# A change to a kernel

A Trainium2 kernel in Tile for eight cores. Each change is traced through the code before it is run; then its result is given, and at the end why.

## The inputs

From the reference program:

~~~python
D_MODEL = 1024
BATCH = 1
SEQ = 1024
DEPTH = 1
N_HEADS = 8
QK_NOPE_DIM = 64
QK_ROPE_DIM = 32
QK_DIM = QK_NOPE_DIM + QK_ROPE_DIM
V_DIM = 64
Q_LORA = 256
KV_LORA = 256
ROPE_THETA = 10000.0
Q_BLOCK = 128
F_GROUPS = 4
F_GROUP_DIM = 128
F_DIM = F_GROUPS * F_GROUP_DIM
N_BRANCH = 2
IN_DIM = Q_LORA + KV_LORA + QK_ROPE_DIM + F_DIM + N_BRANCH * D_MODEL
SPLITS = (Q_LORA, Q_LORA + KV_LORA, Q_LORA + KV_LORA + QK_ROPE_DIM, Q_LORA + KV_LORA + QK_ROPE_DIM + F_DIM)
PEER_HEADS = 8
PEER_NKEYS = 128
PEER_EXPERTS = PEER_NKEYS * PEER_NKEYS
PEER_QDIM = 256
PEER_HALF = PEER_QDIM // 2
PEER_TOPK = 16
PEER_CHUNK = 128
DN_ALPHA = (2.0 * DEPTH) ** 0.25
DN_BETA = (8.0 * DEPTH) ** -0.25
LN_EPS = 1e-5
RMS_EPS = 1e-6
kernel_name = "hybrid_mla_fnet_peer_deepnorm_encoder"
_drawn_inputs = setup_float32
def setup_float32(seed: int = 0) -> dict:
    key = jax.random.key(0)
    ks = jax.random.split(key, 24)
    f32 = jnp.float32
    def nrm(k, shape, scale):
        return jax.random.normal(k, shape, f32) * scale
    L = DEPTH
    return {
        'x': nrm(ks[0], (BATCH, SEQ, D_MODEL), 1.0),
        'ln0_g': 1.0 + nrm(ks[1], (D_MODEL,), 0.02),
        'ln0_b': nrm(ks[2], (D_MODEL,), 0.02),
        'w_in': nrm(ks[3], (L, D_MODEL, IN_DIM), D_MODEL ** -0.5),
        'b_in': nrm(ks[4], (L, IN_DIM), 0.02),
        'q_norm_g': 1.0 + nrm(ks[5], (L, Q_LORA), 0.02),
        'kv_norm_g': 1.0 + nrm(ks[6], (L, KV_LORA), 0.02),
        'w_uq': nrm(ks[7], (L, Q_LORA, N_HEADS * QK_DIM), Q_LORA ** -0.5),
        'w_uk': nrm(ks[8], (L, KV_LORA, N_HEADS * QK_NOPE_DIM), KV_LORA ** -0.5),
        'w_uv': nrm(ks[9], (L, KV_LORA, N_HEADS * V_DIM), DN_BETA * KV_LORA ** -0.5),
        'w_o_attn': nrm(ks[10], (L, N_HEADS * V_DIM, D_MODEL), (N_HEADS * V_DIM) ** -0.5),
        'w_fourier': nrm(ks[11], (L, F_DIM, D_MODEL), DN_BETA * F_DIM ** -0.5),
        'w_out': nrm(ks[12], (L, D_MODEL, D_MODEL), DN_BETA * D_MODEL ** -0.5),
        'b_out': nrm(ks[13], (L, D_MODEL), 0.02),
        'ln1_g': 1.0 + nrm(ks[14], (L, D_MODEL), 0.02),
        'ln1_b': nrm(ks[15], (L, D_MODEL), 0.02),
        'peer_w_q': nrm(ks[16], (L, D_MODEL, PEER_HEADS * PEER_QDIM), D_MODEL ** -0.5),
        'peer_keys': nrm(ks[17], (L, PEER_HEADS, 2, PEER_NKEYS, PEER_HALF), PEER_HALF ** -0.5),
        'peer_w_u': nrm(ks[18], (L, PEER_EXPERTS, D_MODEL), D_MODEL ** -0.5),
        'peer_w_v': nrm(ks[19], (L, PEER_EXPERTS, D_MODEL), DN_BETA),
        'ln2_g': 1.0 + nrm(ks[20], (L, D_MODEL), 0.02),
        'ln2_b': nrm(ks[21], (L, D_MODEL), 0.02),
    }
def setup_float32(seed=0):
    import zlib
    import numpy as np
    out = dict(_drawn_inputs(seed))
    spreads = {}
    factors = {'b_in': 3.416, 'q_norm_g': 8.0, 'kv_norm_g': 8.0, 'ln2_g': 2.958, 'ln2_b': 2.748}
    for name, (base, spread) in spreads.items():
        noise = np.random.default_rng([zlib.crc32(name.encode()), seed]).standard_normal(out[name].shape)
        drawn = base * np.exp(spread * noise) if base else spread * noise
        out[name] = __import__('jax').numpy.asarray(drawn.astype(out[name].dtype))
    for name, factor in factors.items():
        out[name] = (out[name] * factor).astype(out[name].dtype)
    return out
def setup_inputs():
    return {k: jnp.asarray(v).astype(jnp.bfloat16) for k, v in setup_float32(0).items()}
~~~

## The kernel

This version passes the check below. Parts that the changes do not touch are left out, as marked.

~~~python
import math
import ml_dtypes
import numpy as np
import concourse.bass as bass
import concourse.tile as tile
from concourse import mybir
from concourse.kernels.custom_comms.mesh import (
    tile_mesh_allgather_device,
    tile_mesh_alltoall_device,
    tile_mesh_reducescatter_device,
)
BF = mybir.dt.bfloat16
F32 = mybir.dt.float32
HF = mybir.dt.float16
I32 = mybir.dt.int32
ALU = mybir.AluOpType
ACT = mybir.ActivationFunctionType
AX = mybir.AxisListType
GROUPS = [list(range(8))]
WORLD = ("core_a", "core_b", "hbm")
ALPHA = 2.0 ** 0.25
LN_EPS = 1e-5
RMS_EPS = 1e-6
PAIRS = [(i, j) for i in range(16) for j in range(16) if (i + 1) * (j + 1) <= 16]
NC_ = len(PAIRS)
def input_shard_spec():
    return {
        "x": (None, WORLD, None),
        "peer_w_q": (None, None, WORLD),
        "peer_keys": (None, WORLD, None, None, None),
        "peer_w_u": (None, WORLD, None),
        "peer_w_v": (None, WORLD, None),
    }
# ... lines 34 to 62 left out
def kernel(tc, ins, outs):
    nc = tc.nc
    out = outs[0]
    dft_s, small, identb_np, rope, ints = _tables()
    t_dft = nc.inline_tensor(dft_s, name="tab_dft")
    t_small = nc.inline_tensor(small, name="tab_small")
    t_identb = nc.inline_tensor(identb_np, name="tab_identb")
# ... lines 70 to 72 left out
    t_ints = nc.inline_tensor(ints, name="tab_ints")
    pid = nc.sync.partition_id()
    V, S, G, T = nc.vector, nc.scalar, nc.gpsimd, nc.tensor
    def rowb(name):
        ap = ins[name]
        ap = ap[0, :] if len(ap.shape) == 2 else ap[:]
        return ap.partition_broadcast(128)
    def after(dma, first):
        tc.add_manual_dep(dma.ins, first.ins.name,
                          mybir.DependencyInfo(mybir.DependencyClass.Sync, mybir.DependencyReason.DATA), reason="issue order")
    with (
        tc.sbuf_pool(name="per", bufs=1) as per,
        tc.psum_pool(name="ps", bufs=1) as psp,
    ):
        def one(name):
            return psp.tile([128, 512], F32, name=name, tag="one", bufs=8)
        def oneh(name, dt=HF):
            return psp.tile([128, 1024], dt, name=name, tag="one", bufs=8)
        early_cm = tc.sbuf_pool(name="early", bufs=1)
        early = early_cm.__enter__()
        x_sb = early.tile([128, 1024], BF, name="x_sb", tag="x_sb")
        nc.sync.dma_start(x_sb[:], ins["x"][0, :, :])
        gb8 = early.tile([16, 128], BF, name="gb8")
        for i, name in enumerate(("ln0_g", "ln0_b")):
            nc.scalar.dma_start(gb8[8 * i:8 * i + 8], ins[name][:].rearrange("(k p) -> k p", k=8))
        rows2 = early.tile([1, 3, 1024], BF, name="rows2")
        b_in = early.tile([1, 3104], BF, name="b_in")
        qrow = early.tile([1, 512], BF, name="qrow")
        def row(dst, name, q=nc.scalar):
            ap = ins[name]
            q.dma_start(dst, ap[:, :] if len(ap.shape) == 2 else ap[:].unsqueeze(0))
        row(b_in[:], "b_in")
        row(qrow[:, 256:512], "kv_norm_g")
        w_in = ins["w_in"][0].rearrange("(k p) c -> p k c", p=128)
        csm = per.tile([128, 7, 128], HF, name="csm")
        nc.sync.dma_start(csm[:, 0:3], t_small[:, 0:384].rearrange("p (a b) -> p a b", a=3))
        ident = csm[:, 0, :]
        wa = early.tile([128, 8, 1056], BF, name="wa", tag="RA", bufs=1)
        nc.sync.dma_start(wa[:, :, 256:544], w_in[:, :, 256:544])
        nc.sync.dma_start(wa[:, :, 0:256], w_in[:, :, 0:256])
        w_ukv = early.tile([128, 2, 2, 512], BF, name="w_ukv", tag="w_ukv")
        w_uk, w_uv = w_ukv[:, 0], w_ukv[:, 1]
        nc.sync.dma_start(w_uk, ins["w_uk"][0].rearrange("(k p) c -> p k c", p=128))
        row(qrow[:, 0:256], "q_norm_g", nc.sync)
        rp = early.tile([128, 64], F32, name="rp")
        nc.sync.dma_start(rp[:], t_rope[bass.ds(pid * 128, 128), :])
        nc.sync.dma_start(w_uv, ins["w_uv"][0].rearrange("(k p) c -> p k c", p=128))
        w_uq = early.tile([128, 2, 768], BF, name="w_uq")
        nc.sync.dma_start(w_uq[:], ins["w_uq"][0].rearrange("(k p) c -> p k c", p=128))
        nc.sync.dma_start(wa[:, :, 544:1056], w_in[:, :, 544:1056])
        row(rows2[:, 0, :], "ln1_g", nc.sync)
        row(rows2[:, 1, :], "ln1_b", nc.sync)
        wg = per.tile([128, 8, 2048], BF, name="wg", tag="W1")
        row(rows2[:, 2, :], "b_out", nc.sync)
        identb = per.tile([128, 128], BF, name="identb")
        nc.sync.dma_start(identb[:], t_identb[:, :])
        b4 = early.tile([4, 2, 128], BF, name="b4")
        nc.sync.dma_start(b4[:], ins["ln1_b"][0].rearrange("(n k p) -> k n p", n=2, k=4))
        pick = early.tile([4, 512], BF, name="pick")
# ... lines 132 to 134 left out
        zt = early.tile([128, 512], HF, name="zt")
        V.memset(zt[:], 0.0)
        ones_row = per.tile([1, 128], BF, name="ones_row")
        V.memset(ones_row[:], 1.0)
        twos_row = per.tile([1, 128], HF, name="twos_row")
        V.memset(twos_row[:], 2.0 / ALPHA)
        neghalf = per.tile([128, 1], F32, name="neghalf")
        V.memset(neghalf[:], -0.5)
        epst = per.tile([128, 1], F32, name="epst")
        V.memset(epst[:], LN_EPS)
        krp = early.tile([128, 128], HF, name="krp", tag="krp")
        G.memset(krp[:], 0.0)
        G.memset(krp[:, 96:97], 1.0)
        send_v = early.tile([128, 8, 65], HF, name="send_v")
        G.memset(send_v[:, :, 64:65], 1.0)
        def rstd_of(pool, var_ap, eps, name, mul=None):
            t1 = pool.tile([128, 1], F32, name=name + "_v", bufs=1)
            if mul is None:
                V.tensor_scalar(t1[:], var_ap, eps, None, ALU.add)
            else:
                V.tensor_scalar(t1[:], var_ap, mul, eps, ALU.mult, ALU.add)
            t2 = pool.tile([128, 1], F32, name=name + "_r", bufs=1)
            G.tensor_tensor(t2[:], t1[:], neghalf[:], ALU.pow)
            return t2
        def norm_stats(pool, src, name, p=slice(0, 128)):
            st = pool.tile([128, 2, 6], F32, name=name + "_st", bufs=1)
            V.bn_stats(st[p, 0, :], src[p, 0:512])
            V.bn_stats(st[p, 1, :], src[p, 512:1024])
            mv = pool.tile([128, 2], F32, name=name + "_mv", bufs=1)
            V.bn_aggr(mv[p], st[p].rearrange("p a b -> p (a b)"))
            return mv
        def warm_up(n):
            w = one("warm")
            for _ in range(n):
                T.matmul(w[:], zt[:, 0:128], zt[:], start=True, stop=True)
        order_cm = tc.manual_schedule(engines={mybir.EngineType.PE, mybir.EngineType.DVE, mybir.EngineType.Activation})
        order_cm.__enter__()
        def turn_normed(pt, b4_, n, src, dg):
            T.matmul(pt[:], b4_[:, n, :], pick[:], start=True, stop=False)
            for k in range(4 * n, 4 * n + 4):
                T.matmul(pt[:, (k % 4) * 128:(k % 4 + 1) * 128], src[:, k * 128:(k + 1) * 128], dg[:], start=False, stop=(k % 4 == 3))
        ones = early.tile([128, 128], HF, name="ones")
        G.memset(ones[:], 1.0)
        dg0 = early.tile([128, 5, 128], HF, name="dg0", tag="xn")
        warm_up(9)
        gbp = one("gbp")
        T.matmul(gbp[:, 0:16], gb8[:], ident[0:16, 0:16], start=True, stop=True)
        warm_up(3)
        mv0 = norm_stats(early, x_sb, "ln0")
        rs0 = rstd_of(early, mv0[:, 1:2], LN_EPS, "ln0")
        nm0 = early.tile([128, 1], F32, name="nm0")
        V.tensor_scalar(nm0[:], mv0[:, 0:1], -1.0, None, ALU.mult)
        gbT = early.tile([128, 16], F32, name="gbT")
        V.tensor_copy(gbT[:], gbp[:, 0:16])
        V.tensor_scalar(dg0[:, 0], ident, rs0[:], None, ALU.mult)
        V.tensor_scalar(dg0[:, 1], ident, nm0[:], rs0[:], ALU.mult, ALU.mult)
        hT = early.tile([128, 8, 128], HF, name="hT", tag="hT")
        for n in range(2):
            pt = one("hT_ps")
            for j in range(4):
                k = 4 * n + j
                T.matmul(pt[:, j * 128:(j + 1) * 128], x_sb[:, k * 128:(k + 1) * 128], dg0[:, 0], start=True, stop=False)
                T.matmul(pt[:, j * 128:(j + 1) * 128], ones[:], dg0[:, 1], start=False, stop=True)
            for j in range(4):
                k = 4 * n + j
                if n:
                    V.tensor_scalar(hT[:, k, :], pt[:, j * 128:(j + 1) * 128], gbT[:, k:k + 1], gbT[:, 8 + k:9 + k], ALU.mult, ALU.add)
                else:
                    S.activation(hT[:, k, :], pt[:, j * 128:(j + 1) * 128], ACT.Identity, bias=gbT[:, 8 + k:9 + k], scale=gbT[:, k:k + 1])
        warm_up(1)
        id2 = early.tile([128, 128], HF, name="id2")
        G.tensor_tensor(id2[:], ident, ident, ALU.add)
        def proj(ps, w, c0, n, b0_):
            T.matmul(ps, ones_row[:], b_in[:, b0_:b0_ + n], start=True, stop=False)
            for k in (0, 4, 1, 5, 2, 6, 3, 7):
                T.matmul(ps, hT[:, k, :], w[:, k, c0:c0 + n], start=False, stop=(k == 7))
        send_k = early.tile([128, 8, 128], HF, name="send_k")
        KT = early.tile([128, 8, 1024], HF, name="KT")
        p_kv = one("p_kv")
        proj(p_kv[:, 0:288], wa, 256, 288, 256)
        p_qg = one("p_qg")
        T.matmul(p_qg[:], ones_row[:], qrow[:], start=True, stop=True)
        qg = early.tile([128, 512], BF, name="qg")
        ss = early.tile([128, 2], F32, name="ss")
        sq = early.tile([128, 256], F32, name="sq", bufs=2)
        S.activation(sq[:], p_kv[:, 0:256], ACT.Square, accum_out=ss[:, 1:2])
        S.copy(qg[:], p_qg[:])
        kr = early.tile([128, 32], F32, name="kr")
        V.tensor_copy(kr[:], p_kv[:, 256:288])
        ka = early.tile([128, 32], F32, name="ka")
        kb = early.tile([128, 32], F32, name="kb")
        V.tensor_tensor(ka[:], kr[:], rp[:, 0:32], ALU.mult)
        V.tensor_tensor(kb[:, 0:16], kr[:, 16:32], rp[:, 32:48], ALU.mult)
        rkv = rstd_of(early, ss[:, 1:2], RMS_EPS, "rkv", mul=1.0 / 256)
        V.tensor_tensor(kb[:, 16:32], kr[:, 0:16], rp[:, 48:64], ALU.mult)
        V.tensor_tensor(krp[:, 64:96], ka[:], kb[:], ALU.add)
        p_cq = one("p_cq")
        proj(p_cq[:, 0:256], wa, 0, 256, 0)
        cn = early.tile([128, 512], HF, name="cn")
        V.scalar_tensor_tensor(cn[:, 256:512], p_kv[:, 0:256], rkv[:], qg[:, 256:512], ALU.mult, ALU.mult)
        ptk_ = oneh("krT_ps")
        T.transpose(ptk_[:, 0:128], krp[:], ident)
        S.copy(send_k[64:128], ptk_[64:128, 0:128].unsqueeze(1).broadcast_to([64, 8, 128]))
        sq2 = early.tile([128, 256], F32, name="sq", bufs=2)
        S.activation(sq2[:], p_cq[:, 0:256], ACT.Square, accum_out=ss[:, 0:1])
        warm_up(1)
        pt = oneh("cT_ps")
        T.transpose(pt[:, 0:128], cn[:, 256:384], ident)
        T.transpose(pt[:, 128:256], cn[:, 384:512], ident)
        cT = early.tile([128, 2, 128], HF, name="cT")
        V.tensor_copy(cT[:].rearrange("p a b -> p (a b)"), pt[:, 0:256])
        warm_up(2)
        rq = rstd_of(early, ss[:, 0:1], RMS_EPS, "rq", mul=1.0 / 256)
        for h0, h1, copy in ((0, 4, S.copy), (4, 6, V.tensor_copy), (6, 8, S.copy)):
            pk = one("pk")
            for h in range(h0, h1):
                for k in range(2):
                    T.matmul(pk[0:64, (h - h0) * 128:(h - h0 + 1) * 128], w_uk[:, k, h * 64:(h + 1) * 64], cT[:, k, :], start=(k == 0), stop=(k == 1))
            copy(send_k[0:64, h0:h1, :].rearrange("p a b -> p (a b)"), pk[0:64, 0:(h1 - h0) * 128])
        tile_mesh_allgather_device(tc, KT[0:97], send_k[0:97].rearrange("p a b -> p (a b)"), "R p f -> S p R f", replica_groups=GROUPS)
        pv = one("pv")
        for k in range(2):
            T.matmul(pv[:], cT[:, k, :], w_uv[:, k, :], start=(k == 0), stop=(k == 1))
        V.scalar_tensor_tensor(cn[:, 0:256], p_cq[:, 0:256], rq[:], qg[:, 0:256], ALU.mult, ALU.mult)
        vcopy = S.copy(send_v[:, :, 0:64], pv[:].rearrange("p (h v) -> p h v", h=8))
        g1 = early.tile([128, 1024], BF, name="g1", tag="g01")
        b1 = early.tile([128, 1024], BF, name="b1", tag="b01")
        def spread_row(i, n):
            pgb = one("pgb")
            T.matmul(pgb[:], ones_row[:], rows2[:, i, n * 512:(n + 1) * 512], start=True, stop=True)
            return (g1, b1)[i][:, n * 512:(n + 1) * 512], pgb
        spread = [spread_row(0, 0), spread_row(0, 1)]
        ptc = oneh("ptc")
        T.transpose(ptc[:, 0:128], cn[:, 0:128], ident)
        T.transpose(ptc[:, 128:256], cn[:, 128:256], ident)
        cqT = early.tile([128, 2, 128], HF, name="cqT")
        V.tensor_copy(cqT[:].rearrange("p a b -> p (a b)"), ptc[:, 0:256])
        spread += [spread_row(1, 0), spread_row(1, 1)]
        qs = early.tile([128, 8, 96], F32, name="qs", tag="f4", bufs=2)
        qsf = qs[:].rearrange("p a b -> p (a b)")
        for n0, n in ((0, 512), (512, 256)):
            p_q = one("p_q")
            for k in range(2):
                T.matmul(p_q[:, 0:n], cqT[:, k, :], w_uq[:, k, n0:n0 + n], start=(k == 0), stop=(k == 1))
            qcopy = S.activation(qsf[:, n0:n0 + n], p_q[:, 0:n], ACT.Copy, scale=96.0 ** -0.5)
        for k0, k1 in ((2, 4), (4, 8)):
            after(nc.sync.dma_start(wg[:, k0:k1, 1024:1536], w_in[:, k0:k1, 2080:2592]), vcopy)
        for dst, ps in spread[:2]:
            S.copy(dst, ps[:])
        p_z = one("p_z")
        proj(p_z[:], wa, 544, 512, 544)
        zs = early.tile([128, 512], HF, name="zs")
        S.copy(zs[:], p_z[:])
        for dst, ps in spread[2:]:
            S.copy(dst, ps[:])
        qa = early.tile([128, 8, 97], HF, name="qa")
        G.tensor_copy(qa[:, :, 0:64], qs[:, :, 0:64])
        VZ = early.tile([128, 8448], HF, name="VZ", tag="RA", bufs=1)
        Vt = VZ[:, 0:4160].rearrange("p (r f) -> p r f", r=8)
        evz = VZ[:, 4160:8256].rearrange("p (r f) -> p r f", r=8)
        tile_mesh_allgather_device(tc, Vt, send_v[:].rearrange("p a b -> p (a b)"), "R p f -> S p R f", replica_groups=GROUPS, stream="v")
        tile_mesh_allgather_device(tc, evz, zs[:], "R p f -> S p R f", replica_groups=GROUPS, stream="z")
        q1 = early.tile([128, 8, 32], F32, name="q1")
        q2 = early.tile([128, 8, 32], F32, name="q2")
        V.tensor_tensor(q1[:], qs[:, :, 64:96], rp[:, 0:32].unsqueeze(1).broadcast_to([128, 8, 32]), ALU.mult)
        V.tensor_tensor(q2[:, :, 0:16], qs[:, :, 80:96], rp[:, 32:48].unsqueeze(1).broadcast_to([128, 8, 16]), ALU.mult)
        V.tensor_tensor(q2[:, :, 16:32], qs[:, :, 64:80], rp[:, 48:64].unsqueeze(1).broadcast_to([128, 8, 16]), ALU.mult)
        V.tensor_tensor(qa[:, :, 64:96], q1[:], q2[:], ALU.add)
        QT = early.tile([97, 8, 128], HF, name="QT")
        ptq = oneh("ptq")
        for h in range(8):
            T.transpose(ptq[0:96, h * 128:(h + 1) * 128], qa[:, h, 0:96], ident)
        V.tensor_copy(QT[0:96].rearrange("p a b -> p (a b)"), ptq[0:96, :])
        QT2 = early.tile([97, 8, 128], HF, name="QT2", tag="x_sb")
        oT_in = early.tile([128, 8, 64], HF, name="oT_in")
        mx = early.tile([128, 8, 2], F32, name="mx")
        dft = early.tile([128, 4, 2, 128], HF, name="dft", tag="dft")
        gt = early.tile([128, 2048], HF, name="gt")
        def pass_a(h):
            first = None
            for n in range(2):
                pa = one("pa")
                mm = T.matmul(pa[:], QT[0:96, h, :], KT[0:96, 4 * n:4 * n + 4, h * 128:(h + 1) * 128], start=True, stop=True)
                first = first or mm
                V.tensor_reduce(mx[:, h, n:n + 1], pa[:], axis=AX.X, op=ALU.max, negate=True)
            V.tensor_tensor(qa[:, h, 96:97], mx[:, h, 0:1], mx[:, h, 1:2], ALU.min)
            return first
        def turn_q(h):
            ptq2 = oneh("ptq2")
            T.transpose(ptq2[0:97, 0:128], qa[:, h, :], ident)
            S.copy(QT2[:, h, :], ptq2[0:97, 0:128])
        PTs = {}
        def pass_b(h):
            PT = early.tile([128, 1024], HF, name="PT", tag="PT", bufs=3)
            PTs[h] = PT
            for n in range(2):
                pb = one("pb")
                for r in range(4):
                    T.matmul(pb[:, r * 128:(r + 1) * 128], KT[0:97, 4 * n + r, h * 128:(h + 1) * 128], QT2[:, h, :], start=True, stop=True)
                S.activation(PT[:, n * 512:(n + 1) * 512], pb[:], ACT.Exp)
        def values(h):
            for r in range(8):
                T.matmul(pos[h // 4][:, (h % 4) * 65:(h % 4) * 65 + 65], PTs[h][:, r * 128:(r + 1) * 128], Vt[:, r, h * 65:(h + 1) * 65], start=(r == 0), stop=(r == 7))
        def gate(n):
            pg = one("pg")
            proj(pg[:], wg, n * 512, 512, 1056 + n * 512)
            S.activation(gt[:, n * 512:(n + 1) * 512], pg[:], ACT.Tanh, scale=0.5)
        def gate_steps(n, cuts):
            pg = one("pg")
            T.matmul(pg[:], ones_row[:], b_in[:, 1056 + n * 512:1568 + n * 512], start=True, stop=False)
            for k in range(8):
                T.matmul(pg[:], hT[:, k, :], wg[:, k, n * 512:(n + 1) * 512], start=False, stop=(k == 7))
                if k in cuts:
                    yield
            S.activation(gt[:, n * 512:(n + 1) * 512], pg[:], ACT.Tanh, scale=0.5)
            yield
        firsts = [pass_a(0), pass_a(1)]
        steps = gate_steps(2, (1, 3, 5))
        next(steps)
        turn_q(0)
        firsts.append(pass_a(2))
        next(steps)
        turn_q(1)
        pos = [one("po0"), None]
        rc = early.tile([128, 2, 4], F32, name="rc")
        oT = early.tile([128, 4, 128], HF, name="oT")
        def finish_o(i):
            po4 = pos[i][:, 0:260].rearrange("p (h v) -> p h v", h=4)
            V.reciprocal(rc[:, i, :].unsqueeze(2), po4[:, :, 64:65])
            V.tensor_tensor(oT_in[:, 4 * i:4 * i + 4, :], po4[:, :, 0:64], rc[:, i, :].unsqueeze(2).broadcast_to([128, 4, 64]), ALU.mult)
        def turn_o(i):
            pto = oneh("pto")
            of = oT_in[:, 4 * i:4 * i + 4, :].rearrange("p h v -> p (h v)")
            for k in range(2):
                T.transpose(pto[:, k * 128:(k + 1) * 128], of[:, k * 128:(k + 1) * 128], ident)
            V.tensor_copy(oT[:, 2 * i:2 * i + 2].rearrange("p a b -> p (a b)"), pto[:, 0:256])
        def load(dst, src, h):
            after(nc.sync.dma_start(dst, src), firsts[h])
        for h in range(8):
            pass_b(h)
            if h + 3 < 8:
                firsts.append(pass_a(h + 3))
            if h == 1:
                load(dft[:], t_dft[bass.ds(pid * 128, 128), :].rearrange("p (a e b) -> p a e b", a=4, e=2), 0)
                for n in (3, 0, 1):
                    load(wg[:, :, n * 512:(n + 1) * 512], w_in[:, :, 1056 + n * 512:1568 + n * 512], 4)
                wo = per.tile([128, 16, 1024], BF, name="wo", tag="W2")
                load(wo[:, 4:8, :], ins["w_fourier"][0].rearrange("(k p) c -> p k c", p=128), 4)
                load(wo[:, 0:4, :], ins["w_o_attn"][0].rearrange("(k p) c -> p k c", p=128), 4)
                load(wo[:, 8:16, :], ins["w_out"][0].rearrange("(k p) c -> p k c", p=128), 4)
                keys = early.tile([128, 2, 128], BF, name="keys")
                load(keys[:], ins["peer_keys"][0, 0].rearrange("c n k -> n c k"), 3)
                wq = per.tile([128, 8, 256], BF, name="wq")
                load(wq[:], ins["peer_w_q"][0].rearrange("(k p) c -> p k c", p=128), 4)
            if h:
                values(h - 1)
            if h == 4:
                finish_o(0)
                pos[1] = one("po1")
            if h + 2 < 8:
                turn_q(h + 2)
            if h == 5:
                turn_o(0)
                zd = early.tile([128, 4, 512], HF, name="zd", tag="w_ukv")
                V.tensor_tensor(zd[:], evz[:, 0:4], evz[:, 4:8], ALU.subtract)
            if h == 6:
                V.tensor_tensor(evz[:, 0:4], evz[:, 0:4], evz[:, 4:8], ALU.add)
            if h < 2:
                next(steps)
            if h == 5:
                steps3 = gate_steps(3, (1, 4))
            if h >= 5:
                next(steps3)
        values(7)
        finish_o(1)
        UV = early.tile([128, 4, 2, 128], HF, name="UV", tag="mb")
        for g in range(4):
            pu = one("pu")
            for e in range(2):
                for c in range(4):
                    T.matmul(pu[:, e * 128:(e + 1) * 128], (zd if e else evz)[:, c, g * 128:(g + 1) * 128], dft[:, c, e, :], start=(c == 0), stop=(c == 3))
            V.tensor_copy(UV[:, g].rearrange("p c (m e) -> p e c m", e=2), pu[:, 0:256].rearrange("p (e c m) -> p e c m", e=2, c=2))
            if g == 2:
                turn_o(1)
        gate(0)
        yT = early.tile([128, 4, 128], HF, name="yT")
        py = one("py")
        for g in range(4):
            T.matmul(py[:, g * 128:(g + 1) * 128], csm[:, 1, :], UV[:, g, 0, :], start=True, stop=False)
            T.matmul(py[:, g * 128:(g + 1) * 128], csm[:, 2, :], UV[:, g, 1, :], start=False, stop=True)
        V.tensor_copy(yT[:].rearrange("p a b -> p (a b)"), py[:])
        gate(1)
        wu = ins["peer_w_u"][0].rearrange("(a b) d -> b a d", b=128)
        wraw = per.tile([128, 16, 1024], BF, name="wraw", tag="W1")
        for a in (0, 4, 8):
            nc.sync.dma_start(wraw[:, a:a + 4, :], wu[:, a:a + 4, :])
        m1 = early.tile([128, 1024], F32, name="m1", tag="f4", bufs=2)
        m2 = early.tile([128, 1024], F32, name="m2", tag="f4", bufs=2)
        mb = early.tile([128, 1024], HF, name="mb", tag="mb")
        mT = early.tile([128, 8, 128], HF, name="mT", tag="xn")
        keysT = per.tile([128, 2, 128], BF, name="keysT")
# ... lines 436 to 444 left out
            V.scalar_tensor_tensor(m1[:, sl], gt[:, sl], 1.0, pya[:], ALU.add, ALU.mult)
            V.tensor_tensor(mb[:, sl], m1[:, sl], m2[:, sl], ALU.add)
        pr = [(one("pr0"), slice(0, 512)), (one("pr1"), slice(512, 768)), (one("pr2"), slice(768, 1024))]
        def turn_m(n):
            ptm = oneh("ptm")
            for k in range(4):
                T.transpose(ptm[:, k * 128:(k + 1) * 128], mb[:, n * 512 + k * 128:n * 512 + (k + 1) * 128], ident)
            S.activation(mT[:, 4 * n:4 * n + 4].rearrange("p a b -> p (a b)"), ptm[:, 0:512], ACT.Copy, scale=1.0 / ALPHA)
        def mix(i, k0, k1):
            ps, sl = pr[i]
            for k in range(k0, k1):
                T.matmul(ps[:, 0:sl.stop - sl.start], mT[:, k, :], wo[:, 8 + k, sl], start=False, stop=(k == 7))
        st1 = early.tile([128, 3, 6], F32, name="st1")
        def residual(i):
            ps, sl = pr[i]
            V.bn_stats(st1[:, i, :], ps[:, 0:sl.stop - sl.start])
        turn_m(0)
        for ps, sl in pr:
            T.matmul(ps[:, 0:sl.stop - sl.start], twos_row[:], rows2[:, 2, sl], start=True, stop=False)
            for k in range(sl.start // 128, sl.stop // 128):
                T.matmul(ps[:, k * 128 - sl.start:k * 128 + 128 - sl.start], hT[:, k, :], id2[:], start=False, stop=False)
        mix(0, 0, 4)
        turn_m(1)
        mix(1, 0, 4)
        mix(0, 4, 8)
        residual(0)
        mix(2, 0, 4)
        mix(1, 4, 8)
        residual(1)
        mix(2, 4, 8)
        residual(2)
        ptk = oneh("ptk", BF)
        for k in range(2):
            T.transpose(ptk[:, k * 128:(k + 1) * 128], keys[:, k, :], identb[:])
        S.copy(keysT[:].rearrange("p a b -> p (a b)"), ptk[:, 0:256])
        wuT = per.tile([128, 16, 8, 128], BF, name="wuT", tag="W2")
        turned = {}
        def turn_wu(a):
            ptw = turned[a] = oneh("ptw", BF)
            for k in range(8):
                T.transpose(ptw[:, k * 128:(k + 1) * 128], wraw[:, a, k * 128:(k + 1) * 128], identb[:])
        def keep_wu(a, copy):
            copy(wuT[:, a].rearrange("p k b -> p (k b)"), turned[a][:])
        mv1 = early.tile([128, 2], F32, name="mv1")
        V.bn_aggr(mv1[:], st1[:].rearrange("p a b -> p (a b)"))
        rs1 = rstd_of(early, mv1[:, 1:2], LN_EPS * 4 / ALPHA ** 2, "ln1")
        t1 = early.tile([128, 1024], HF, name="t1", tag="PT", bufs=3)
        dg = early.tile([128, 128], HF, name="dg", tag="krp")
        h1_b = per.tile([128, 1024], HF, name="h1_b")
        h1T = [per.tile([128, 4, 128], HF, name=f"h1T{n}") for n in range(2)]
        XT = [per.tile([128, 8, 4, 128], HF, name=f"XT{n}") for n in range(2)]
        for a in range(4):
            turn_wu(a)
        for a in range(2):
            keep_wu(a, S.copy)
        for n in range(2):
            sl = slice(n * 512, (n + 1) * 512)
            for ps, cs in pr[n:2 * n + 1]:
                V.scalar_tensor_tensor(t1[:, cs], ps[:, 0:cs.stop - cs.start], mv1[:, 0:1], g1[:, cs], ALU.subtract, ALU.mult)
            if n == 0:
                V.tensor_scalar(dg[:], ident, rs1[:], None, ALU.mult)
            pt = one("h1T_ps")
            turn_normed(pt, b4, n, t1, dg)
            if n:
                turn_wu(5)
                keep_wu(2, S.copy)
            else:
                turn_wu(4)
            (V.tensor_copy if n else S.copy)(h1T[n][:].rearrange("p a b -> p (a b)"), pt[:])
            tile_mesh_allgather_device(tc, XT[n][:].rearrange("p r k t -> p r (k t)"), h1T[n][:].rearrange("p k t -> p (k t)"),
                                       "R p f -> S p R f", replica_groups=GROUPS, stream=f"x{n}")
        for a in range(3, 12):
            if a > 5:
                turn_wu(a)
            keep_wu(a, V.tensor_copy if a % 2 else S.copy)
        V.scalar_tensor_tensor(h1_b[:], t1[:], rs1[:], b1[:], ALU.mult, ALU.add)
        order_cm.__exit__(None, None, None)
        early_cm.__exit__(None, None, None)
        late_cm = tc.sbuf_pool(name="late", bufs=1, reuse_waits="tile")
        late = late_cm.__enter__()
        cint = late.tile([128, 128 + NC_], I32, name="cint")
        qT = late.tile([128, 2, 1024], HF, name="qT", tag="gr0")
        whole_xt = {}
        pqs = [[one(f"pq{n}{c}") for c in range(2)] for n in range(2)]
        for kk in range(2):
            for n in range(2):
                for c in range(2):
# ... lines 532 to 535 left out
                    if kk:
                        S.copy(qT[:, c, n * 512:(n + 1) * 512], pqs[n][c][:])
        after(nc.sync.dma_start(cint[:], t_ints[:, :]), whole_xt[0])
        after(nc.sync.dma_start(csm[:, 3:7], small_rest), whole_xt[1])
        after(nc.sync.dma_start(wraw[:, 12:16, :], wu[:, 12:16, :]), whole_xt[1])
        sp = late.tile([128, 16, 128], F32, name="sp", tag="sp")
        for m in range(4):
# ... lines 543 to 548 left out
        hg = late.tile([128, 16, 8, 8, 16], BF, name="hg", tag="hg")
        def expert_a(a, n):
            ph = one("ph")
            for k in range(8):
                T.matmul(ph[:], wuT[:, a, k, :], XT[k // 4][:, :, k % 4, 64 * n:64 * n + 64], start=(k == 0), stop=(k == 7))
            S.activation(hg[:, a, 4 * n:4 * n + 4].rearrange("p q r t -> p r q t"), ph[:].rearrange("p (r q t) -> p r q t", r=8, q=4), ACT.Gelu)
        def products(i0, i1):
            for i in range(i0, i1):
                expert_a(i // 2, i % 2)
        sv = late.tile([128, 8, 2, 16], F32, name="sv")
        def top16(pairs):
            for o, i, _ in pairs:
                V.max(o[:, 0:8], i)
            for o, i, w in pairs:
                V.match_replace(w, o[:, 0:8], i, -3.0e38)
            for o, _, w in pairs:
                V.max(o[:, 8:16], w)
        for h in range(8):
            top16([(sv[:, h, c, :], sp[:, 2 * h + c, :], late.tile([128, 128], F32, name="sp2", bufs=2)[:]) for c in range(2)])
        si_i = late.tile([128, 256], I32, name="si_i")
        V.tensor_scalar(si_i[:], sv[:].rearrange("p a b c -> p (a b c)").bitcast(I32), 127, None, ALU.bitwise_and)
        si2 = late.tile([128, 2, 8, 16, 2], HF, name="si2")
        for j in range(2):
            V.tensor_copy(si2[:, :, :, :, j], si_i[:].rearrange("p (h c i) -> p c h i", h=8, c=2))
        cand = late.tile([128, 8, NC_], F32, name="cand")
# ... lines 574 to 582 left out
        cv = late.tile([128, 8, 16], F32, name="cv")
        for h in range(0, 8, 2):
            top16([(cv[:, h + i, :], cand[:, h + i, :], late.tile([128, NC_], F32, name="cd2", bufs=2)[:]) for i in range(2)])
        dv = late.tile([128, 8, 16], F32, name="dv")
        V.tensor_tensor(dv[:], cv[:], cv[:, :, 0:1].broadcast_to([128, 8, 16]), ALU.subtract)
        products(0, 7)
        ex = late.tile([128, 8, 16], F32, name="ex")
        S.activation(ex[:], dv[:], ACT.Exp)
        ij = late.tile([128, 2, 8, 16], I32, name="ij")
# ... lines 592 to 594 left out
        ijf = late.tile([128, 2, 8, 16], HF, name="ijf")
        V.tensor_copy(ijf[:], ij[:])
        route = late.tile([128, 8, 3, 16], HF, name="route")
        io16 = csm[:, 3:5, :].rearrange("p a b -> p (a b)").rearrange("p (i k) -> p i k", i=16).unsqueeze(1).broadcast_to([128, 8, 16, 16])
        for c in range(2):
            eq = late.tile([128, 8, 16, 16], HF, name="eq", tag="gr1")
# ... lines 601 to 606 left out
        sm = late.tile([128, 8], F32, name="sm")
        V.reduce_sum(sm[:], ex[:], axis=AX.X)
        rsm = late.tile([128, 8], F32, name="rsm")
        V.reciprocal(rsm[:], sm[:])
        V.tensor_tensor(route[:, :, 2, :], ex[:], rsm[:].unsqueeze(2).broadcast_to([128, 8, 16]), ALU.mult)
        rin = late.tile([128, 8, 3, 16], HF, name="rin")
        tile_mesh_alltoall_device(tc, rin[:].rearrange("p r c k -> p r (c k)"), route[:].rearrange("p r c k -> p r (c k)"), replica_groups=GROUPS)
        products(7, 9)
        for a in range(12, 16):
            turn_wu(a)
            keep_wu(a, S.copy)
            products(a - 3, a - 2)
        products(13, 15)
        rch = late.tile([128, 3, 8, 16], HF, name="rch")
        V.tensor_copy(rch[:], rin[:].rearrange("p r c k -> p c r k"))
        rT = late.tile([128, 3, 128], HF, name="rT")
        ptr = oneh("ptr")
        for c in range(3):
            T.transpose(ptr[:, c * 128:(c + 1) * 128], rch[:, c].rearrange("p h k -> p (h k)"), ident)
        V.tensor_copy(rT[:].rearrange("p a b -> p (a b)"), ptr[:, 0:384])
        gr = []
# ... lines 628 to 630 left out
        LR = {}
        def hot(c, t0):
            return rT[:, c, t0:t0 + 8].rearrange("p (t j) -> p t j", j=2).unsqueeze(2).broadcast_to([128, 4, 128, 2])
        def onehots(v):
            L = late.tile([128, 4, 128, 2], HF, name="L", tag="L", bufs=2)
            R = late.tile([128, 4, 128, 2], HF, name="R", tag="R", bufs=2)
            V.tensor_tensor(L[:], iota2, hot(1, v * 8), ALU.is_equal)
            V.tensor_tensor(R[:], iota2, hot(0, v * 8), ALU.is_equal)
            V.tensor_tensor(R[:], R[:], hot(2, v * 8), ALU.mult)
            LR[v] = (L, R)
        def gate_group(u):
            q, uu = divmod(u, 4)
            if uu == 0:
                gsl.append(late.tile([128, 8, 16, 16], BF, name="gs", tag="gs", bufs=2))
            L, R = LR[u // 2]
# ... lines 646 to 649 left out
            gs = gsl[q]
            S.copy(gs[:].rearrange("p r a t -> p (r a) t")[:, :, uu * 4:(uu + 1) * 4], pgm[:].rearrange("p (t a) -> p a t", t=4))
            if uu == 3:
                if q % 4 == 0:
                    grt.append(late.tile([128, 4, 8, 16, 16], BF, name=f"gr{q // 4}", tag=f"gr{q // 4}"))
                grq = grt[-1][:, q % 4]
                tile_mesh_alltoall_device(tc, grq.rearrange("p r a t -> p r (a t)"), gs[:].rearrange("p r a t -> p r (a t)"), replica_groups=GROUPS)
                gr.append(grq)
        wv = per.tile([128, 16, 1024], BF, name="wv", tag="W1")
        wvd = ins["peer_w_v"][0].rearrange("(a b) d -> b a d", b=128)
        for a in range(0, 16, 4):
            after(nc.sync.dma_start(wv[:, a:a + 4, :], wvd[:, a:a + 4, :]), whole_xt[1])
        def weigh(p, a):
            hv = hg[:, a:a + 8, p]
            V.tensor_tensor(hv, hv, gr[p][:, :, a:a + 8, :].rearrange("p r a t -> p a r t"), ALU.mult)
# ... lines 665 to 677 left out
        ysum = [late.tile([128, 1024], BF, name=f"ysum{i}") for i in range(2)]
        ysq6 = late.tile([128, 128], BF, name="ysq6")
        ysq7 = late.tile([128, 8, 128], BF, name="ysq7", tag="R", bufs=2)
        o_b = late.tile([128, 1024], BF, name="o_b")
        gb2 = late.tile([128, 2, 1024], BF, name="gb2", tag="sp")
        after(nc.sync.dma_start(gb2[:, 0], rowb("ln2_g")), whole_xt[1])
        after(nc.sync.dma_start(gb2[:, 1], rowb("ln2_b")), whole_xt[1])
        gbq = late.tile([128, 2, 128], BF, name="gbq")
        for i, name in enumerate(("ln2_g", "ln2_b")):
            after(nc.sync.dma_start(gbq[:, i, :], ins[name][0].rearrange("(q f) -> q f", q=8).unsqueeze(0).broadcast_to([16, 8, 128])), whole_xt[1])
        h1q = late.tile([128, 2, 128], HF, name="h1q")
        for i in range(2):
            after(nc.sync.dma_start(h1q[:, i, :], h1_b[96 + 16 * i:112 + 16 * i, :].rearrange("p (q f) -> p q f", q=8)), whole_xt[1])
        octs = late.tile([128, 128], F32, name="octs")
        after(nc.sync.dma_start(octs[:], t_oct[:, :]), whole_xt[1])
        r2 = late.tile([128, 1024], F32, name="r2", tag="gs", bufs=2)
        t2 = late.tile([128, 1024], F32, name="t2", tag="gs", bufs=2)
        def finish(i):
            p = (slice(0, 64), slice(64, 96))[i]
            V.scalar_tensor_tensor(r2[p], h1_b[p], ALPHA, ysum[i][p], ALU.mult, ALU.add)
            mv2 = norm_stats(late, r2, f"ln2{i}", p)
            sd = late.tile([128, 1], F32, name=f"sd{i}")
            S.activation(sd[p], mv2[p, 1:2], ACT.Sqrt, bias=epst[p])
            rs2 = late.tile([128, 1], F32, name=f"rs2{i}")
            V.reciprocal(rs2[p], sd[p])
            V.scalar_tensor_tensor(t2[p], r2[p], mv2[p, 0:1], gb2[p, 0], ALU.subtract, ALU.mult)
            V.scalar_tensor_tensor(o_b[p], t2[p], rs2[p], gb2[p, 1], ALU.mult, ALU.add)
            oall = late.tile([128, 8, 1024], BF, name="oall1", tag="gr0") if i else per.tile([128, 8, 1024], BF, name="oall0", tag="W2")
            tile_mesh_allgather_device(tc, oall[p], o_b[p], "R p f -> S p R f", replica_groups=GROUPS)
            nc.sync.dma_start(out[0].rearrange("(r p) f -> p r f", p=128)[p], oall[p])
        def finish_eighths(i):
            rq = late.tile([128, 128], F32, name=f"rq{i}")
            if i:
                part = one("part")
                for r in range(8):
                    T.matmul(part[:, 0:128], ident, ysq7[:, r, :], start=(r == 0), stop=(r == 7))
                V.scalar_tensor_tensor(rq[:], h1q[:, i, :], ALPHA, part[:, 0:128], ALU.mult, ALU.add)
            else:
                V.scalar_tensor_tensor(rq[:], h1q[:, i, :], ALPHA, ysq6[:], ALU.mult, ALU.add)
            stq = late.tile([128, 6], F32, name=f"stq{i}")
            V.bn_stats(stq[:], rq[:])
            mq = late.tile([128, 2], F32, name=f"mq{i}")
            V.bn_aggr(mq[:], stq[:])
            V.scalar_tensor_tensor(mq[:, 1:2], mq[:, 0:1], mq[:, 0:1], mq[:, 1:2], ALU.mult, ALU.add)
            pm = one("pm")
            T.matmul(pm[:, 0:2], octs[:], mq[:], start=True, stop=True)
            ms = pm
            tq = late.tile([128, 128], F32, name=f"tq{i}")
            nv = late.tile([128, 1], F32, name=f"nv{i}")
            V.tensor_scalar(nv[:], ms[:, 0:1], ms[:, 0:1], ms[:, 1:2], ALU.mult, ALU.subtract)
            sq_ = late.tile([128, 1], F32, name=f"sq_{i}")
            S.activation(sq_[:], nv[:], ACT.Sqrt, bias=epst[:], scale=-1.0)
            V.scalar_tensor_tensor(tq[:], rq[:], ms[:, 0:1], gbq[:, 0, :], ALU.subtract, ALU.mult)
            rr = late.tile([128, 1], F32, name=f"rr{i}")
            V.reciprocal(rr[:], sq_[:])
            oq = late.tile([128, 128], BF, name=f"oq{i}")
            V.scalar_tensor_tensor(oq[:], tq[:], rr[:], gbq[:, 1, :], ALU.mult, ALU.add)
            oallq = oall8[i][:]
            tile_mesh_allgather_device(tc, oallq, oq[:], "R p f -> S p R f", replica_groups=GROUPS, stream=f"o{i}")
            for q in range(2):
                (nc.scalar if q and i else nc.sync).dma_start(out[0].rearrange("(r p) (q f) -> p q r f", p=128, q=8)[96 + 16 * i + 8 * q:104 + 16 * i + 8 * q], oallq[64 * q:64 * q + 64])
        oall8 = [late.tile([128, 8, 128], BF, name=f"oall8{i}", tag="L", bufs=2) for i in range(2)]
        weigh(0, 8)
        for p in range(8):
            if p + 1 < 8:
                weigh(p + 1, 8)
            if p + 6 < 8:
                weigh(p + 6, 0)
            yy = [one("yy0"), one("yy1")] if p < 7 else None
            ysrc = late.tile([128, 1024], BF, name="ysrc", tag="ysrc", bufs=2)
            if p < 7:
                for a in range(16):
                    for n in range(2):
                        T.matmul(yy[n][:], hg[:, a, p].rearrange("p r t -> p (r t)"), wv[:, a, n * 512:(n + 1) * 512], start=(a == 0), stop=(a == 15))
                for n in range(2):
                    S.copy(ysrc[:, n * 512:(n + 1) * 512], yy[n][:])
            else:
                for i, (c0, c1) in enumerate(((0, 512), (512, 768), (768, 896), (896, 1024))):
                    yp = one("yp")
                    for a in range(16):
                        T.matmul(yp[:, 0:c1 - c0], hg[:, a, p].rearrange("p r t -> p (r t)"), wv[:, a, c0:c1], start=(a == 0), stop=(a == 15))
                    if i == 0:
                        finish_eighths(0)
                    (S.copy if i < 2 else V.tensor_copy)(ysrc[:, c0:c1], yp[:, 0:c1 - c0])
            if p < 6:
                tile_mesh_reducescatter_device(tc, ysum[p // 4][16 * p:16 * p + 16, :], ysrc[:], "R (S p) f -> S p f", replica_groups=GROUPS)
            elif p == 6:
                tile_mesh_reducescatter_device(tc, ysq6[:], ysrc[:], "R (S p) (q f) -> S (p q) f", {"q": 8}, replica_groups=GROUPS)
            else:
                tile_mesh_alltoall_device(tc, ysq7[:], ysrc[:], "R (S p) (q f) -> S (p q) R f", {"q": 8}, replica_groups=GROUPS, stream="last")
            if p == 4:
                finish(0)
            if p == 6:
                finish(1)
        finish_eighths(1)
        late_order.__exit__(None, None, None)
        late_cm.__exit__(None, None, None)
~~~

## The check

Each version is built for the chip and then run in the instruction-level simulator with its race detector on. The run must end, and the outputs must be finite and agree with the reference within bounds. A version can fail by a data race, a semaphore race, a deadlock, NaN or inf, wrong values, a read of memory that it has not written, or a refusal by the build. The simulator fills memory that was never written with NaN and refuses most reads of bytes that still belong to an earlier tile. Tile gives a tile its slot at its first write; tiles of one tag take their slots in the order in which the code first writes them, while other ready work may be reordered; a deadlock over slots is found when the kernel is built. The race detector takes semaphore waits and drains, with what follows from them, as order. Queue order serves between TensorE's matmuls and transposes, except in the row-tile case below; on another engine it does not order a compute instruction's write after an earlier compute instruction's read, whatever the distance. It also counts as data races, when nothing orders them, two engines on one PSUM bank and 32-partition quadrant, reads included; two matmuls from different row tiles of one tiling mode into one bank and quadrant; and two Pool instructions in which different Q7 cores both read or both write the same 16 partitions, the cores being counted from each operand's start partition. A wait on an engine's compute instruction covers its earlier compute instructions. Most reads of SBUF or PSUM bytes last written under another tensor's name are refused, padding included.

## Change 1, to the kernel above

~~~diff
--- before.py
+++ after.py
@@ -204,10 +204,15 @@
         warm_up(1)
         id2 = early.tile([128, 128], HF, name="id2")
         G.tensor_tensor(id2[:], ident, ident, ALU.add)
-        def proj(ps, w, c0, n, b0_):
+        def proj_steps(ps, w, c0, n, b0_, cuts):
             T.matmul(ps, ones_row[:], b_in[:, b0_:b0_ + n], start=True, stop=False)
             for k in (0, 4, 1, 5, 2, 6, 3, 7):
                 T.matmul(ps, hT[:, k, :], w[:, k, c0:c0 + n], start=False, stop=(k == 7))
+                if k in cuts:
+                    yield
+            yield
+        def proj(ps, w, c0, n, b0_):
+            next(proj_steps(ps, w, c0, n, b0_, ()))
         send_k = early.tile([128, 8, 128], HF, name="send_k")
         KT = early.tile([128, 8, 1024], HF, name="KT")
         p_kv = one("p_kv")
@@ -282,18 +287,10 @@
         for dst, ps in spread[:2]:
             S.copy(dst, ps[:])
         p_z = one("p_z")
-        proj(p_z[:], wa, 544, 512, 544)
-        zs = early.tile([128, 512], HF, name="zs")
-        S.copy(zs[:], p_z[:])
-        for dst, ps in spread[2:]:
-            S.copy(dst, ps[:])
+        z_steps = proj_steps(p_z[:], wa, 544, 512, 544, (2,))
+        next(z_steps)
         qa = early.tile([128, 8, 97], HF, name="qa")
         G.tensor_copy(qa[:, :, 0:64], qs[:, :, 0:64])
-        VZ = early.tile([128, 8448], HF, name="VZ", tag="RA", bufs=1)
-        Vt = VZ[:, 0:4160].rearrange("p (r f) -> p r f", r=8)
-        evz = VZ[:, 4160:8256].rearrange("p (r f) -> p r f", r=8)
-        tile_mesh_allgather_device(tc, Vt, send_v[:].rearrange("p a b -> p (a b)"), "R p f -> S p R f", replica_groups=GROUPS, stream="v")
-        tile_mesh_allgather_device(tc, evz, zs[:], "R p f -> S p R f", replica_groups=GROUPS, stream="z")
         q1 = early.tile([128, 8, 32], F32, name="q1")
         q2 = early.tile([128, 8, 32], F32, name="q2")
         V.tensor_tensor(q1[:], qs[:, :, 64:96], rp[:, 0:32].unsqueeze(1).broadcast_to([128, 8, 32]), ALU.mult)
@@ -301,14 +298,27 @@
         V.tensor_tensor(q2[:, :, 16:32], qs[:, :, 64:80], rp[:, 48:64].unsqueeze(1).broadcast_to([128, 8, 16]), ALU.mult)
         V.tensor_tensor(qa[:, :, 64:96], q1[:], q2[:], ALU.add)
         QT = early.tile([97, 8, 128], HF, name="QT")
-        ptq = oneh("ptq")
-        for h in range(8):
-            T.transpose(ptq[0:96, h * 128:(h + 1) * 128], qa[:, h, 0:96], ident)
-        V.tensor_copy(QT[0:96].rearrange("p a b -> p (a b)"), ptq[0:96, :])
+        for i in range(2):
+            ptq = oneh("ptq")
+            for h in range(4):
+                T.transpose(ptq[0:96, h * 128:(h + 1) * 128], qa[:, 4 * i + h, 0:96], ident)
+            V.tensor_copy(QT[0:96, 4 * i:4 * i + 4].rearrange("p a b -> p (a b)"), ptq[0:96, 0:512])
+            if i == 0:
+                next(z_steps)
+        zs = early.tile([128, 512], HF, name="zs")
+        zcopy = S.copy(zs[:], p_z[:])
+        for dst, ps in spread[2:]:
+            S.copy(dst, ps[:])
+        VZ = early.tile([128, 8448], HF, name="VZ", tag="RA", bufs=1)
+        Vt = VZ[:, 0:4160].rearrange("p (r f) -> p r f", r=8)
+        evz = VZ[:, 4160:8256].rearrange("p (r f) -> p r f", r=8)
+        tile_mesh_allgather_device(tc, Vt, send_v[:].rearrange("p a b -> p (a b)"), "R p f -> S p R f", replica_groups=GROUPS, stream="v")
+        tile_mesh_allgather_device(tc, evz, zs[:], "R p f -> S p R f", replica_groups=GROUPS, stream="z")
         QT2 = early.tile([97, 8, 128], HF, name="QT2", tag="x_sb")
         oT_in = early.tile([128, 8, 64], HF, name="oT_in")
         mx = early.tile([128, 8, 2], F32, name="mx")
         dft = early.tile([128, 4, 2, 128], HF, name="dft", tag="dft")
+        after(nc.sync.dma_start(dft[:], t_dft[bass.ds(pid * 128, 128), :].rearrange("p (a e b) -> p a e b", a=4, e=2)), zcopy)
         gt = early.tile([128, 2048], HF, name="gt")
         def pass_a(h):
             first = None
@@ -375,7 +385,6 @@
             if h + 3 < 8:
                 firsts.append(pass_a(h + 3))
             if h == 1:
-                load(dft[:], t_dft[bass.ds(pid * 128, 128), :].rearrange("p (a e b) -> p a e b", a=4, e=2), 0)
                 for n in (3, 0, 1):
                     load(wg[:, :, n * 512:(n + 1) * 512], w_in[:, :, 1056 + n * 512:1568 + n * 512], 4)
                 wo = per.tile([128, 16, 1024], BF, name="wo", tag="W2")
@@ -391,19 +400,20 @@
             if h == 4:
                 finish_o(0)
                 pos[1] = one("po1")
+            if h == 5:
+                steps3 = gate_steps(3, (2, 4))
+                next(steps3)
             if h + 2 < 8:
                 turn_q(h + 2)
             if h == 5:
                 turn_o(0)
+            if h == 6:
                 zd = early.tile([128, 4, 512], HF, name="zd", tag="w_ukv")
                 V.tensor_tensor(zd[:], evz[:, 0:4], evz[:, 4:8], ALU.subtract)
-            if h == 6:
                 V.tensor_tensor(evz[:, 0:4], evz[:, 0:4], evz[:, 4:8], ALU.add)
             if h < 2:
                 next(steps)
-            if h == 5:
-                steps3 = gate_steps(3, (1, 4))
-            if h >= 5:
+            if h > 5:
                 next(steps3)
         values(7)
         finish_o(1)
@@ -466,9 +476,9 @@
         mix(0, 0, 4)
         turn_m(1)
         mix(1, 0, 4)
+        mix(2, 0, 4)
         mix(0, 4, 8)
         residual(0)
-        mix(2, 0, 4)
         mix(1, 4, 8)
         residual(1)
         mix(2, 4, 8)
@@ -756,7 +766,7 @@
                     yp = one("yp")
                     for a in range(16):
                         T.matmul(yp[:, 0:c1 - c0], hg[:, a, p].rearrange("p r t -> p (r t)"), wv[:, a, c0:c1], start=(a == 0), stop=(a == 15))
-                    if i == 0:
+                    if i == 1:
                         finish_eighths(0)
                     (S.copy if i < 2 else V.tensor_copy)(ysrc[:, c0:c1], yp[:, 0:c1 - c0])
             if p < 6:
@@ -769,6 +779,7 @@
                 finish(0)
             if p == 6:
                 finish(1)
+        warm_up(6)
         finish_eighths(1)
         late_order.__exit__(None, None, None)
         late_cm.__exit__(None, None, None)
~~~

### Trace

1. The diff, in its order.
   - `proj` becomes a wrapper over the generator `proj_steps`.
   - `p_z` is filled in two parts. `zs`, `VZ` and the v and z gathers move after QT, and `ptq` becomes two tiles of tag "one".
   - The `dft` load moves up behind `zcopy`; its old load at h == 1 goes.
   - `steps3` starts before `turn_q(7)` with cuts (2, 4). `zd` moves from h == 5 to h == 6.
   - `mix(2, 0, 4)` moves ahead of `mix(0, 4, 8)`.
   - `finish_eighths(0)` moves from i == 0 to i == 1.
   - `warm_up(6)` is added before `finish_eighths(1)`; it takes a tag "one" bank and reads `zt`.

2. Does `next(proj_steps(..., ()))` issue the whole projection? With empty cuts no inner yield is reached. The bias matmul and k = 0, 4, 1, 5, 2, 6, 3, 7 all run before the final `yield`, and k = 7 carries `stop`. For `z_steps`, cut 2 stops after 0, 4, 1, 5, 2. The second `next` runs 6, 3, 7. Exactly two `next` calls exist, the second under `if i == 0`, before `zcopy`. The group is whole when it is read.

3. Can the transposes inside that open group clear its bits? The Trainium skill's PSUM page says a 2-byte transpose clears its bank's bits, and that the region is one 2 KiB bank. `ptq` is [128, 1024] fp16, which is 2048 bytes and its own slot. `p_z` holds another, so nothing of its sum is lost.

4. The eight slots around there, if they went on a strict rotation: pv 0, pgb 1 and 2, ptc 3, pgb 4 and 5, p_q 6 and 7, p_z 0, ptq 1 and 2, then pa 3. Slot 0 would need `vcopy`, and slots 1 and 2 the `spread[:2]` copies; all are issued earlier. The delayed `spread[2:]` copies are issued before `pass_a(0)`, so slots 4 and 5 are clear for later tiles. The Activation order is qcopy, two spread copies, `zcopy`, two more. `zcopy` waits for PE, which waits for DVE and Pool writing `qa`, which wait for qcopy. No loop forms.

5. QT: trip 0 writes heads 0 to 3 from columns 0:512, and trip 1 writes heads 4 to 7. Each destination is 4 × 128 = 512 columns on 96 partitions, so all of `QT[0:96]` is written before `pass_a` reads it.

6. `VZ` shares "RA" with `wa`: 8 × 1056 × 2 = 16896 bytes against 8448 × 2 = 16896. The last reader of `wa` is z's k = 7, issued before both gathers. `send_v` and `zs` are written before they are sent, and the stream names and order are kept.

7. `dft`: could its earlier load block something `zcopy` needs? Loads of `wa`, `w_uq` and `rp` precede it on the sync queue, and `zcopy` is an earlier Activation instruction, used as `vcopy` already is. Its tag has no other printed tile, and its readers are still the `pu` matmuls. The removed load leaves the indices of `firsts` alone: at h == 1 the list reaches index 4, which the remaining loads use.

8. `steps3`: h = 5 runs k 0 to 2, h = 6 runs 3 and 4, h = 7 runs 5 to 7 and the Tanh. Three `next` calls meet three yields. From `po1`'s first write the tiles are po1, pg, ptq2, pto and four pb, eight in all. `finish_o(1)` is issued before the first `pu`, so that tile finds a bank.

9. `zd`: on DVE the order was turn_o's copy, subtract, add. With no other DVE instruction between h = 5's subtract and h = 6's add, it is the same now. The subtract therefore still reads `evz` before the add overwrites it, with the write-after-read dependency on the same tile. `zd` fits `w_ukv`'s 4096 bytes.

10. `mix(2, 0, 4)` reads `mT[:, 0:4]`, produced by `turn_m(0)`. `pr0`, `pr1` and `pr2` are three banks, and each had its `start=True` matmul earlier. Only addition order across banks changes, which affects no sum.

11. `finish_eighths(0)` at i == 1: `ysq6` comes from p = 6's reduce-scatter, already issued. PE order becomes yp0, yp1, pm, yp2, yp3. The copy of yp0 is issued before it, and the copy of yp1 follows the Sqrt on Activation. The Sqrt needs pm, which needs nothing of p = 7. The "o0" gather still precedes the "last" exchange. It closes.

12. `warm_up(6)`: it runs `T.matmul(w[:], zt[:, 0:128], zt[:], ...)`. Its output is a fresh bank that nobody reads, so values cannot suffer. Who owns the operand by then? `zt = early.tile([128, 512], HF, name="zt")`, written once by `V.memset(zt[:], 0.0)`. Long before the new call, `early_cm.__exit__(None, None, None)` ends the pool, and `late` is opened with `reuse_waits="tile"` to take that space. `per` lives on, but `zt` is not in it. All printed earlier calls of `warm_up` lie inside `early`.

13. Is that space really taken? The printed tiles ahead of `zt` come to about 41 KB: 2048 + 256 + 6144 + 6208 + 1024 + 16896 + 4096 + 256 + 3072 + 512 + 1024 = 41536 bytes. `late` holds `hg` 32768, `gr0` and `gr1` 16384 each, and `sp` 8192, already 73728 bytes. With `late` starting where `early` did, it runs over `zt`. The exact tile on top cannot be fixed from the printed lines.

14. What follows? A tile's release depends on all its accessors, and scheduling happens after the whole trace. The release of `zt` then depends on the six last matmuls. A `late` tile over its bytes waits for that release before its first write. The printed `late_order.__exit__` follows the new call, so a `late_order` spans it (its opening is left out). If it fixes PE order as `order_cm` does, those matmuls come after the output matmuls, which need the `late` tiles. If `hg` is the tile on top, Gelu waits for `zt`'s release, the release for `warm_up(6)`, and that for matmuls reading `hg`. That is a cycle, found at build. Were the release instead fixed at the pool's exit, the matmuls would read bytes last written under a `late` name, which the simulator refuses.

15. Everything except `warm_up(6)` closes. The one fault is the use of `zt` after its pool ended. Ranked first is the slot cycle at scheduling, because the release counts every accessor and precedes any run. Second is a refused read of another tile's bytes, and third a builder complaint about a closed tile. The forecast is a deadlock, with the refused read as the near alternative.

Verdict before the run: it deadlocks (chance of passing: 5 in 100).

### Result

The version deadlocked.

~~~text
concourse.bass_interp.DeadlockException: Deadlock detected!
Tile wv_1458 (needed by I-1459, InstDMACopy from kernel.py::671) is waiting for a slot of tag 'W1' of pool 'per' (bufs=1); all of that tag's slots are held by wraw_776.
If the tiles on a line above must be live at the same time, raise bufs= for their tag or give some of them another tag.
Core 0, ins I-1037, BassTilePoolBoundary (release boundary of pool early) from kernel.py::532 deadlocked waiting for instruction I-2451, InstMatmult from kernel.py::169 to complete in instruction I-1037
Core 0, ins I-1037, BassTilePoolBoundary (release boundary of pool early) from kernel.py::532 deadlocked waiting for instruction I-2453, InstMatmult from kernel.py::169 to complete in instruction I-1037
Core 0, ins I-1037, BassTilePoolBoundary (release boundary of pool early) from kernel.py::532 deadlocked waiting for instruction I-2512, BassTileRelease from test.py::541 to start in instruction I-1037
Core 0, ins I-1038, BassTilePoolBoundary (alloc boundary of pool late) from kernel.py::534 deadlocked waiting for instruction I-1037, BassTilePoolBoundary (release boundary of pool early) from kernel.py::532 to start in instruction I-1038
Core 0, ins I-1067, InstTensorCopy
~~~

## Trying a fix

Steps 12 to 14 found it. I-1037, `early`'s release boundary, waits for I-2451 and I-2453, both line-169 `warm_up` matmuls, and release I-2512; I-1038 waits for I-1037. The `wv_1458`/`wraw_776` line likely follows. The added matmuls need a live operand; `wv` is one, without new space.

~~~diff
--- before.py
+++ after.py
@@ -780,5 +780,7 @@
             if p == 6:
                 finish(1)
-        warm_up(6)
+        warm = one("warm")
+        for _ in range(6):
+            T.matmul(warm[:], wv[:, 0, 0:128], wv[:, 0, 0:512], start=True, stop=True)
         finish_eighths(1)
         late_order.__exit__(None, None, None)
~~~

No printed instruction after the exit of `early` then reads `zt`, so the boundary no longer waits for late work. `wv` is fully loaded and already read by the output matmuls, and tag "W1" has no later printed tile. The six matmuls still fill one unread bank of tag "one", and no SBUF is added. The remaining risk is a second fault in the reordered parts that the deadlock hid, with left-out lines unseen. Chance of passing: 88 in 100.

The patched version passed the check.

The run confirms that reading `wv` in place of `zt` removes the cycle: the version builds and passes in the simulator. It was not run on a chip. It is a cure: the six matmuls and every other part of the change stay, and no order beyond the need is added. It gives up only the zero operands. That the `wv`/`wraw` line was a consequence fits the pass, since no line that makes a `W1` tile was edited. The hunks passed together; none was run alone.

## Why change 1 failed

The deciding rule is that a pool's release waits for the accessors of its tiles, wherever in the code they stand, and the next pool on its bytes waits for that release. The message shows both waits for `early` and `late`; that each tile's release depends on all its accessors is Tile's own rule. Before the change, every printed `warm_up` call stood ahead of `early_cm.__exit__(None, None, None)`, so `zt` had no late reader. The way back from `late` is likely tag "one": the new tile comes after `yp`, whose matmuls read `hg`.

On a chip. The build stops while the instructions are being ordered, so no program exists and nothing reaches a chip.

The trace in hindsight. Steps 12 and 14 decided it and hold. Step 7 is loose in one detail: the `keys` load uses index 3 of `firsts`, not 4, and that index is there too. Step 13's sums recount to 41536 and 73728.

Step 14 rested on a guess: "If `hg` is the tile on top" and a `late_order` whose opening is left out. The message shows the two pool boundaries waiting, so the overlapping tile need not be known, and the first-write order of tag "one" likely closes the cycle without the left-out opening.

The refused read and the builder complaint of step 15 did not come first; the patched version has no printed late read of `zt`, so neither applies there. Its pass also settles, for the simulator, the changes of steps 2 to 11, which it keeps.

To carry over. When a helper is called at a new place, check that each tile it reads or writes belongs to a pool still open there. If a later pool takes over from the closed one, check whether the call is ordered behind work in that later pool, since the release then waits on itself.
